# A change to a kernel

A Trainium2 kernel in raw Bass. Each change is traced through the code before it is run; then its result is given, and at the end why.

## The inputs

From the reference program:

~~~python
D_MODEL = 1024
BATCH = 1
SEQ = 256
DEPTH = 2
N_MIXERS = 2
N_A_LAYERS = (DEPTH + 1) // 2
N_B_LAYERS = DEPTH // 2
RMS_EPS = 1e-6
RWKV_HEAD = 64
RWKV_HEADS = D_MODEL // RWKV_HEAD
LORA_DECAY = 64
LORA_AAA = 64
LORA_GATE = 160
RWKV_GN_EPS = 64e-5
N_SHIFT = 6
RET_HEADS = 4
RET_QK = D_MODEL // RET_HEADS
RET_V = 2 * RET_QK
RET_CHUNK = 128
ROPE_BASE = 10000.0
D_FF = 2816
N_EXPERTS = 8
TOP_K = 2
D_FF_EXPERT = 3584
kernel_name = "hybrid_rwkv7_retnet_moe"
_drawn_inputs = setup_inputs
def setup_inputs(seed: int = 0) -> dict:
    key = jax.random.key(seed)
    ks = iter(jax.random.split(key, 48))
    D = D_MODEL
    NA, NB = N_A_LAYERS, N_B_LAYERS
    H, N = RWKV_HEADS, RWKV_HEAD
    def nrm(shape, scale):
        return jax.random.normal(next(ks), shape, jnp.float32) * scale
    def uni(shape, lo, hi):
        return jax.random.uniform(next(ks), shape, jnp.float32, lo, hi)
    inp = {}
    inp["x"] = nrm((BATCH, SEQ, D), 1.0)
    inp["norm_mix"] = 1.0 + nrm((DEPTH, D), 0.02)
    inp["norm_ffn"] = 1.0 + nrm((DEPTH, D), 0.02)
    inp["norm_final"] = 1.0 + nrm((D,), 0.02)
    inp["a_mu"] = uni((NA, N_SHIFT, D), 0.0, 1.0)
    inp["a_wr"] = nrm((NA, D, D), D ** -0.5)
    inp["a_wk"] = nrm((NA, D, D), D ** -0.5)
    inp["a_wv"] = nrm((NA, D, D), D ** -0.5)
    inp["a_wo"] = nrm((NA, D, D), D ** -0.5)
    inp["a_w0"] = uni((NA, D), -6.0, 1.0)
    inp["a_w1"] = nrm((NA, D, LORA_DECAY), D ** -0.5)
    inp["a_w2"] = nrm((NA, LORA_DECAY, D), 0.1 * LORA_DECAY ** -0.5)
    inp["a_a0"] = nrm((NA, D), 0.1)
    inp["a_a1"] = nrm((NA, D, LORA_AAA), D ** -0.5)
    inp["a_a2"] = nrm((NA, LORA_AAA, D), 0.1 * LORA_AAA ** -0.5)
    inp["a_g1"] = nrm((NA, D, LORA_GATE), D ** -0.5)
    inp["a_g2"] = nrm((NA, LORA_GATE, D), LORA_GATE ** -0.5)
    inp["a_kk"] = 0.85 + nrm((NA, D), 0.05)
    inp["a_ka"] = 1.0 + nrm((NA, D), 0.05)
    inp["a_rk"] = nrm((NA, H, N), 0.1)
    inp["a_gn_w"] = 1.0 + nrm((NA, D), 0.02)
    inp["a_gn_b"] = nrm((NA, D), 0.02)
    inp["b_wq"] = nrm((NB, D, RET_HEADS * RET_QK), D ** -0.5)
    inp["b_wk"] = nrm((NB, D, RET_HEADS * RET_QK), D ** -0.5)
    inp["b_wv"] = nrm((NB, D, RET_HEADS * RET_V), D ** -0.5)
    inp["b_wg"] = nrm((NB, D, RET_HEADS * RET_V), D ** -0.5)
    inp["b_wo"] = nrm((NB, RET_HEADS * RET_V, D), (RET_HEADS * RET_V) ** -0.5)
    inp["f_w1"] = nrm((NA, D, D_FF), D ** -0.5)
    inp["f_w3"] = nrm((NA, D, D_FF), D ** -0.5)
    inp["f_w2"] = nrm((NA, D_FF, D), D_FF ** -0.5)
    inp["m_router"] = nrm((NB, D, N_EXPERTS), D ** -0.5)
    inp["m_w1"] = nrm((NB, N_EXPERTS, D, D_FF_EXPERT), D ** -0.5)
    inp["m_w3"] = nrm((NB, N_EXPERTS, D, D_FF_EXPERT), D ** -0.5)
    inp["m_w2"] = nrm((NB, N_EXPERTS, D_FF_EXPERT, D), D_FF_EXPERT ** -0.5)
    return inp
def setup_inputs(seed=0):
    import zlib
    import numpy as np
    out = dict(_drawn_inputs(seed))
    spreads = {}
    factors = {'norm_final': 2.992, 'a_w1': 4.64, 'a_w2': 4.962}
    for name, (base, spread) in spreads.items():
        noise = np.random.default_rng([zlib.crc32(name.encode()), seed]).standard_normal(out[name].shape)
        drawn = base * np.exp(spread * noise) if base else spread * noise
        out[name] = __import__('jax').numpy.asarray(drawn.astype(out[name].dtype))
    for name, factor in factors.items():
        out[name] = (out[name] * factor).astype(out[name].dtype)
    return out
~~~

## The kernel

This version passes the check below. Parts that the changes do not touch are left out, as marked.

~~~python
import math
from contextlib import ExitStack
import numpy as np
import concourse.bass as bass
from concourse import mybir
F32 = mybir.dt.float32
F32R = mybir.dt.float32r
I32 = mybir.dt.int32
ALU = mybir.AluOpType
ACT = mybir.ActivationFunctionType
AX = mybir.AxisListType
P = 128
D = 1024
T = 256
KT = D // P
# ... lines 16 to 18 left out
NH, HN = 16, 64
# ... lines 20 to 22 left out
LEVELS = 6
# ... lines 24 to 26 left out
NE = 8
# ... lines 28 to 97 left out
def build(nc, x, consts, qconsts, tabs, params, rows, rstream, pstream, mstream, out):
    ctx = ExitStack()
    with ctx:
        def sb(name, cols, dt=F32):
            return ctx.enter_context(nc.sbuf_tensor(name, [P, cols], dt))
        def sem(name):
            return ctx.enter_context(nc.semaphore(name))
        PAIR_COLS, WORK = PAIRS * 2 * UNIT, 25088
        with nc.sbuf_tensor("mem", [P, RING * UNIT + PAIR_COLS + WORK], F32) as mem:
# ... lines 107 to 120 left out
        ps = ctx.enter_context(nc.psum_tensor("ps", [P, 8, 512], F32))
        def slot(p):
            return mem[:, p * SLOT:(p + 1) * SLOT]
# ... lines 124 to 152 left out
        gtok = blk(14).rearrange("p (t d) -> p t d", t=TT)
        vtok_r = blk(15).rearrange("p (t d) -> p t d", t=TT)
        AR = blk(16, 2).rearrange("p (n c x t) -> p n c x t", n=NP, c=NC, x=2)
        ygT = fm(blk(16))
# ... lines 157 to 160 left out
        for n in (6, 10):
            whole = blk(n, 2)
            part = {k: whole[:, at:at + 1024] for k, at in (("W1", 0), ("W0", 2048), ("H", 3072))}
# ... lines 164 to 177 left out
        wo2 = blk(6, 2)
# ... lines 179 to 183 left out
        gsd0 = small[:, 208:224]
# ... lines 185 to 192 left out
        uT2 = [None] + [wk(a, 4096, "k x t", workr, k=KT, x=2) for a in (17408, 2048)]
# ... lines 194 to 255 left out
        s_wo = [sem(f"rwkv_output_weights_{c}") for c in range(2)]
# ... lines 257 to 281 left out
        s_pe = sem("projection_stored")
# ... lines 283 to 287 left out
        s_AR = sem("AR_ready")
# ... lines 289 to 291 left out
        s_cb = sem("gate_terms_ready")
        s_job = sem("core_bank_ready")
        s_jd = sem("core_stored_by_vector")
        s_ja = sem("core_stored_by_scalar")
        s_seed = [sem(f"inverse_seeds_ready_{i}") for i in range(2)]
        s_gm0 = sem("first_group_mean_ready")
# ... lines 298 to 303 stand in the diff
        s_ygT = sem("ygT_ready")
        s_acc = sem("block_output_ready")
        s_fh = sem("ffn_hidden_ready")
        s_fc = sem("ffn_low_columns_copied")
# ... lines 308 to 350 left out
        s_ma = sem("moe_act_ready")
        s_ye = sem("expert_output_stored")
        s_fin = sem("final_ready")
        s_fin0 = sem("first_final_tile_ready")
# ... lines 355 to 365 stand in the diff
            c, _, n = name[1:].partition(".")
            slot_of[name[0], int(c), int(n or 0)] = int(s)
        jobs = list(slot_of)
# ... lines 369 to 375 stand in the diff
            count.update({(j, who): n + 1 for n, j in enumerate(mine)})
        def stored(job):
            if job[0] == "G":
                return [(s_ygT, 2 * job[1] + 2)]
            return [(s_ja if who == "a" else s_jd, count[job, who]) for who in stores[job]]
        def made(job):
            return s_job, number[job] + 1
        def jbank(job, half=None):
            s = 2 * slot_of[job]
            if half is None:
                return ps[:, s:s + 2, :].rearrange("p b n -> p (b n)")
            return ps[:, s + half, :]
        def rows_at(half, flip):
# ... lines 389 to 396 stand in the diff
        rjobs += [("o", i, "d") for i in range(8)] + [("t", i, "d") for i in range(8)]
        rnum = {j[:2]: n for n, j in enumerate(rjobs)}
        rcount = {}
        for who in "ad":
# ... lines 401 to 415 left out
        def turned(n, k):
            return ps[:, (k % 4 if n == 3 else k) // 2, (k % 2) * T:(k % 2 + 1) * T]
# ... lines 418 to 423 left out
        def _(sp):
            for t in range(TT):
                sp.dma_start(hv[:, t, :], x[:, t, :]).then_inc(s_x[t], 16)
            for i in range(R_UNITS):
# ... lines 428 to 430 left out
                if i == KT:
                    sp.dma_start(lora1, rstream[0, :, 0:KT * 288]).then_inc(s_l1, 16)
                    sp.dma_start(lora2, rstream[0, :, KT * 288:KT * 288 + D]).then_inc(s_l2, 16)
                    sp.dma_start(gate2a, rstream[1, :, 0:D]).then_inc(s_l3, 16)
                    sp.dma_start(gate2b, rstream[1, 0:32, D:2 * D].unsqueeze(0).to_broadcast([4, 32, D])).then_inc(s_l3, 16)
# ... lines 436 to 444 left out
                sp.dma_start(r_unit(i).rearrange("p (c n) -> p c n", c=2),
                             rstream[w:w + 2, :, k * 512:(k + 1) * 512].rearrange("c p n -> p c n")
                             ).then_inc(s_ra[i % R_RING], 16)
            for c in range(2):
                if c:
# ... lines 450 to 456 stand in the diff
                    sp.wait_ge(s_acc, 3)
                sp.dma_start(unit(i), pstream[i]).then_inc(s_w[i % RING], 16)
            peeled = (PRE - RING) % RING
            for i in range(RING, RING + peeled):
# ... lines 461 to 496 left out
        def _(pool):
            chain = [0]
            def link(ins):
                chain[0] += 1
                ins.then_inc(p_step, 1)
                pool.wait_ge(p_step, chain[0])
# ... lines 503 to 511 left out
            nc.gpsimd.tensor_tensor(BKh[:, :, 0:NC - 1, :], BK.rearrange("p n c x t -> p n c (x t)")[:, :, 0:NC - 1, :],
                                    gC.rearrange("p (n c) -> p n c", c=NC)[:, :, 0:NC - 1].unsqueeze(3).to_broadcast(
# ... lines 514 to 518 left out
            nc.gpsimd.tensor_tensor(seeds, seeds, eye.unsqueeze(1).to_broadcast([P, 32, 64]),
                                    ALU.add).then_inc(s_seed[1], 1)
            pool.wait_ge(s_pz, 1)
            for c in range(NC):
# ... lines 523 to 527 left out
                nc.gpsimd.tensor_copy(UV[r0:r0 + 64, c], vtok_r[r0:r0 + 64, c // 2, :].rearrange(
                    "p (h v) -> p h v", h=NH)).then_inc(s_uv, 1)
# ... lines 530 to 533 left out
            v4 = vtok_r.rearrange("p t (h v) -> p (t h) v", h=NH)
            link(nc.gpsimd.tensor_tensor(v4, v4, bon.rearrange("p t h -> p (t h)").unsqueeze(2).to_broadcast(
                [P, TT * NH, HN]), ALU.mult))
            link(nc.gpsimd.tensor_tensor(vtok_r, vtok_r, gnb.unsqueeze(1).to_broadcast([P, TT, D]), ALU.add))
            nc.gpsimd.tensor_tensor(vtok_r, vtok_r, gtok, ALU.mult).then_inc(s_cb, 1)
            nc.gpsimd.tensor_tensor(gtok, gtok, gnw.unsqueeze(1).to_broadcast([P, TT, D]), ALU.mult).then_inc(s_cb, 1)
            y0 = yS[:, 0]
            y0f = y0.rearrange("p h v -> p (h v)")
            pool.wait_ge(s_gm0, 1)
            nc.gpsimd.tensor_tensor(y0, y0, gsum.unsqueeze(2).to_broadcast([P, NH, HN]), ALU.subtract).then_inc(s_gc0, 1)
# ... lines 544 to 553 stand in the diff
            nc.gpsimd.tensor_tensor(gdiag, ident.unsqueeze(1).to_broadcast([P, KT, P]),
                                    par[:, V_NF1 * KT:(V_NF1 + 1) * KT].unsqueeze(2).to_broadcast([P, KT, P]),
                                    ALU.mult).then_inc(s_gd4, 1)
            pool.wait_ge(s_zero, 16 * FILLS)
# ... lines 558 to 575 left out
        def _(a):
# ... lines 577 to 594 left out
            def norm_high(n, v, c):
                a.wait_ge(s_nt, turns_for(n, c))
                for k in range(4 * c, 4 * c + 4):
                    act_f(uT2[n][:, k, 0, :], turned(n, k), ACT.Copy, scale=vec(v, k)).then_inc(s_uTa, 1)
            def split(i):
# ... lines 600 to 602 left out
                act_f(pair(i)[0], unit(i), ACT.Copy).then_inc(s_hi, 1)
# ... lines 604 to 606 left out
            a.dma_start(gnw, rows[0:1, :].to_broadcast([P, D])).then_inc(s_q, 16)
            a.dma_start(gnb, rows[1:2, :].to_broadcast([P, D])).then_inc(s_q, 16)
# ... lines 609 to 611 left out
            def store(j, dst, q, function=ACT.Copy):
# ... lines 613 to 616 left out
            act_f(lor[0:64, :], b[0:64, 0:T], ACT.Tanh)
            act_f(lor[64:128, :], b[64:128, 0:T], ACT.Copy).then_inc(s_pe, 1)
            a.wait_ge(s_kkr, 1)
            act_f(sqT, kkT, ACT.Square).then_inc(s_sq, 1)
            act_f(sg1, take(J_G1)[:, 0:T], ACT.Sigmoid).then_inc(s_pe, 1)
            b = take(J_G1 + 1)
            for r in range(4):
                ins = act_f(sg2[32 * r:32 * r + 32, :], b[0:32, 0:T], ACT.Sigmoid)
# ... lines 625 to 629 left out
            for q in range(4):
                for j, dst, v in ((J_WA + 2 * q, dT, V_W0), (J_WA + 2 * q + 1, aT, V_A0)):
                    b = take(j)
                    for i in range(2):
                        k = 2 * q + i
                        ins = act_f(fm(dst)[:, k, :], b[:, i * T:(i + 1) * T], ACT.Sigmoid, bias=vec(v, k))
# ... lines 636 to 642 left out
            for q in range(4):
                b = take(J_G + q)
                act_f(gtok[:, q % 2, (q // 2) * 512:(q // 2 + 1) * 512], b, ACT.Copy).then_inc(s_pe, 1)
            for j in jobs:
                kind, c, n = j
                up = 64 * (1 - c % 2)
                if "a" in stores[j]:
                    a.wait_ge(*made(j))
                    if kind == "V":
                        act_f(vtok_r[:, c // 4, c % 4 * T:(c % 4 + 1) * T], jbank(j, 0)[:, 0:T], ACT.Copy).then_inc(s_ja, 1)
                    elif kind == "B":
                        act_f(BKT[:, 2 * c:2 * c + 2, 0:NC - 1, :].rearrange("p n c k -> p n (c k)"),
                              jbank(j).rearrange("p (n s) -> p n s", n=2)[:, :, 0:(NC - 1) * P], ACT.Copy).then_inc(s_ja, 1)
                    elif kind == "H":
                        act_f(sets[c]["H"].rearrange("p b n s -> p (b n s)"), jbank(j), ACT.Copy).then_inc(s_ja, 1)
                    elif kind == "X":
                        at = rows_at(0, c % 2)
                        act_f(Xst[at].rearrange("p n v -> p (n v)"), jbank(j, 0)[at, :], ACT.Copy).then_inc(s_ja, 1)
                    elif kind == "U":
                        act_f(UV[up:up + 64, c, 0::2, :], jbank(j, 0)[up:up + 64, :].rearrange("p (n v) -> p n v", n=NP),
                              ACT.Copy).then_inc(s_ja, 1)
                    elif kind == "Y":
# ... lines 665 to 672 stand in the diff
                          ACT.Square).then_inc(s_gq0, 1)
                    a.preload_act_table(ACT.Sqrt)
                if number[j] == gn_root_after or j == ("Y", 1, 0):
                    first = number[j] == gn_root_after
                    a.wait_ge(s_gv, 1 if first else 2)
                    act_f(gsd0 if first else gsd, gvar, ACT.Sqrt).then_inc(s_gs, 1)
# ... lines 679 to 688 left out
            def ffn_high(f):
                a.wait_ge(s_fa, f + 1)
                act_f(hTh[:, f, :], a32[:, f % 2, :], ACT.Copy).then_inc(s_fah, 1)
            a.wait_ge(s_nil, 1)
            for f in range(FT):
# ... lines 694 to 696 left out
                act_f(low2[:, f % 2], hidden_banks(f)[:, :, T:2 * T], ACT.Copy).then_inc(s_fc, 1)
# ... lines 698 to 704 left out
                if f % 2 and f // 2 < FILLS:
                    for rows_, done in ((sent, s_zero), (back, s_yw)):
                        n = (NI + 1) * P // FILLS
                        a.dma_start(rows_[f // 2 * n:(f // 2 + 1) * n, :].rearrange("(p i) (b d) -> p (i b) d", p=P, b=2),
                                    nil.unsqueeze(1).to_broadcast([P, 2 * n // P, 512])).then_inc(done, 16)
# ... lines 710 to 728 left out
            for j in rjobs:
                kind, i, who = j
                bank = ps[:, rnum[j[:2]] % 8, :]
                if kind == "o":
# ... lines 733 to 737 left out
                    act_f(osq, bank, ACT.Square, accum_out=rss[:, i:i + 1]).then_inc(s_oss, 1)
                    if i == 3:
                        o_deviation(0)
                elif kind in "vg":
# ... lines 742 to 747 left out
                    act_f(dst[:, i % 2, (i // 2) * 512:(i // 2 + 1) * 512], bank,
                          ACT.Copy if kind == "v" else ACT.Silu, scale=sd[:, 4 + i % 2:5 + i % 2]).then_inc(s_rA, 1)
                elif kind == "t":
                    t, kg = i // 4, i % 4
                    a.wait_ge(s_rj, rnum[j[:2]] + 1)
                    act_f(ogTh[:, 4 * kg:4 * kg + 4, t * P:(t + 1) * P], bank.rearrange("p (k s) -> p k s", k=4),
                          ACT.Copy).then_inc(s_rA, 1)
# ... lines 755 to 758 left out
            def split_first(i):
                a.wait_ge(s_w[i % RING], 16 * (i // RING + 1))
                act_f(pair(i)[0], unit(i), ACT.Copy).then_inc(s_hi, 1)
            def routing_gain(c):
                a.wait_ge(s_nt, turns_for(3, c))
                for k in (4 * c, 4 * c + 1):
                    act_f(uT3[:, k, :], turned(3, k), ACT.Copy, scale=vec(V_NF1, k)).then_inc(s_uTa, 1)
# ... lines 766 to 769 left out
            act_f(grow.rearrange("p (b n) -> p b n", b=2), ps[:, 2:4, :], ACT.Copy).then_inc(s_gr, 1)
# ... lines 771 to 778 left out
            a.dma_start(gfin, rows[2:3, :].to_broadcast([P, D])).then_inc(s_gf, 16)
            a.wait_ge(s_rr, 1)
            a.wait_ge(s_gm, 4)
            for t in range(TT):
                act_f(xn_[:, t, :], xn_[:, t, :], ACT.Copy, scale=sd[:, 6 + t:7 + t]).then_inc(s_xn, 1)
# ... lines 784 to 786 left out
            def gathered_high(before):
                for g in range(2):
                    a.wait_ge(s_xg, before + g + 1)
                    act_f(xeTh[:, 4 * g:4 * g + 4, :], ps[:, 2 + g, :].rearrange("p (k s) -> p k s", k=4),
                          ACT.Copy).then_inc(s_xh, 1)
            def store_output(items):
# ... lines 793 to 795 left out
                act_f(ysb[:, 512:1024], ps[:, 5, :], ACT.Copy).then_inc(s_ye, 1)
# ... lines 797 to 799 left out
            def item(e, last, first=False):
                def split_e(lo, hi):
                    for n in range(lo, hi):
# ... lines 803 to 805 left out
                        act_f(pair(i)[0], unit(i), ACT.Copy).then_inc(s_hi, 1)
                def act_high(i):
                    a.wait_ge(s_gp, e * FJ + (i + 1))
                    act_f(actTh[:, i % 2], ps[:, 6 + i % 2, :].rearrange("p (g s) -> p g s", g=4),
                          ACT.Copy).then_inc(s_ga, 1)
# ... lines 811 to 847 left out
            for c in range(2):
                a.wait_ge(s_lo6, c + 1)
                act_f(yh[:, c * 512:(c + 1) * 512], ps[:, 4 + c, :], ACT.Copy).then_inc(s_yh, 1)
# ... lines 851 to 860 left out
            act_f(xn_[:, 0, :], hg, ACT.Copy, scale=sd[:, 8:9]).then_inc(s_fin0, 1)
        @block.vector
        def _(v):
            chain = [0]
            V = nc.vector
            def link(ins):
                chain[0] += 1
                ins.then_inc(d_step, 1)
                v.wait_ge(d_step, chain[0])
# ... lines 870 to 920 left out
            def difference(k):
                v.wait_ge(s_u, k + 1)
                V.tensor_tensor(dxT[:, k, :], uP[:, k, 0:T], uP[:, k, 1:T + 1], ALU.subtract).then_inc(s_dx, 1)
            def mixed(n, k):
                v.wait_ge(s_dx, k + 1)
                V.scalar_tensor_tensor(out=mix[n][:, k, :], in0=dxT[:, k, :], scalar=vec(V_MU + n, k),
                                       in1=uP[:, k, 1:T + 1], op0=ALU.mult, op1=ALU.add).then_inc(s_mx[n], 1)
# ... lines 928 to 963 left out
            V.tensor_copy(gC.unsqueeze(2), gT.rearrange("p (c t) -> p c t", t=CH)[:, :, CH - 1:CH])
# ... lines 965 to 977 left out
            def group_norm(t, step):
                y = yS[:, t]
                yf = y.rearrange("p h v -> p (h v)")
                tmp = UV[:, 0]
                bc = lambda z: z.unsqueeze(2).to_broadcast([P, NH, HN])
                if step == 0:
                    for done in stored(("Y", t, 0)):
                        v.wait_ge(*done)
                    link(V.tensor_reduce(gsum, y, AX.X, ALU.add))
                    link(V.tensor_scalar(gsum, gsum, 1.0 / HN, None, ALU.mult))
# ... lines 988 to 991 left out
                elif step == 3:
                    link(V.tensor_reduce(gvar, tmp, AX.X, ALU.add))
                    V.tensor_scalar(gvar, gvar, 1.0 / HN, GN_EPS, ALU.mult, ALU.add).then_inc(s_gv, 1)
# ... lines 995 to 999 left out
                elif step == 6:
                    v.wait_ge(s_cb, 2)
                    link(V.tensor_tensor(yf, yf, gtok[:, t, :], ALU.mult))
                else:
                    V.tensor_tensor(yf, yf, vtok_r[:, t, :], ALU.add).then_inc(s_yg[t], 1)
            def first_group_norm(step):
                y = yS[:, 0]
                if step == 0:
                    for done in stored(("Y", 0, 0)):
                        v.wait_ge(*done)
                    link(V.tensor_reduce(gsum, y, AX.X, ALU.add))
                    V.tensor_scalar(gsum, gsum, 1.0 / HN, None, ALU.mult).then_inc(s_gm0, 1)
                elif step == 1:
                    v.wait_ge(s_gq0, 1)
                    link(V.tensor_reduce(gvar, UV[:, 0], AX.X, ALU.add))
                    V.tensor_scalar(gvar, gvar, 1.0 / HN, GN_EPS, ALU.mult, ALU.add).then_inc(s_gv, 1)
                else:
# ... lines 1017 to 1022 stand in the diff
                if "d" in stores[j] and kind != "S":
                    v.wait_ge(*made(j))
                if kind == "Z":
                    V.tensor_copy(bon[:, c, :], jbank(j)[:, 0:16]).then_inc(s_jd, 1)
                elif kind == "Q":
                    V.tensor_tensor(Qm[c][:, 8 * n:8 * n + 8, :], jbank(j).rearrange("p (h t) -> p h t", h=8),
                                    qc[:, Q_MASK:Q_MASK + P].unsqueeze(1).to_broadcast([P, 8, P]),
                                    ALU.mult).then_inc(s_jd, 1)
                elif kind in "MN":
                    V.tensor_tensor(sets[c]["flat"]["W0" if kind == "M" else "H"], jbank(j).rearrange("p (x s) -> p x s", s=64),
# ... lines 1033 to 1036 left out
                elif kind == "W":
                    if j == ("W", 1, 1):
                        v.wait_ge(s_z, 1)
                    V.tensor_tensor(sets[c]["flat"][f"W{n % 2}"], jbank(j).rearrange("p (x s) -> p x s", s=64),
# ... lines 1041 to 1043 left out
                elif kind == "H" and n == LEVELS:
                    V.scalar_tensor_tensor(out=sets[c]["flat"]["H"], in0=jbank(j).rearrange("p (x s) -> p x s", s=64), scalar=0.5,
                                           in1=wide(Q_HALF, 16), op0=ALU.mult, op1=ALU.add).then_inc(s_jd, 1)
                elif kind == "X":
                    at = rows_at(1, c % 2)
                    V.tensor_copy(Xst[at].rearrange("p n v -> p (n v)"), jbank(j, 1)[at, :]).then_inc(s_jd, 1)
                elif kind == "U":
                    up = 64 * (1 - c % 2)
                    V.tensor_copy(UV[up:up + 64, c, 1::2, :],
                                  jbank(j, 1)[up:up + 64, :].rearrange("p (n v) -> p n v", n=NP)).then_inc(s_jd, 1)
                elif kind == "S":
                    new, b3 = St[c], jbank(j, 0).rearrange("p (n v) -> p n v", n=NP)
                    v.wait_ge(*made(j))
                    if c == 0:
                        V.tensor_copy(new, b3).then_inc(s_jd, 1)
                    else:
                        V.tensor_tensor(new, St[3], b3, ALU.add).then_inc(s_jd, 1)
                    if c < NC - 2:
                        g = gC.rearrange("p (n c) -> p n c", c=NC)[:, :, c + 1:c + 2].to_broadcast([P, NP, 64])
                        v.wait_ge(s_jd, count[j, "d"])
                        link(V.tensor_tensor(St[3], new, g, ALU.mult))
                elif kind == "G":
                    V.tensor_copy(ygT[:, 4:8, c * P:(c + 1) * P],
                                  jbank(j, 1).rearrange("p (k s) -> p k s", k=4)).then_inc(s_ygT, 1)
                if number[j] in gn_after:
                    for step in gn_after[number[j]]:
                        first_group_norm(step)
                elif j == ("Y", 1, 0):
                    for step in range(GN_STEPS):
# ... lines 1073 to 1089 left out
            for f in range(FT):
# ... lines 1091 to 1093 left out
                V.tensor_tensor(both2[:, f % 2], low2[:, f % 2], hidden_banks(f)[:, :, 0:T], ALU.add).then_inc(s_ft, 1)
# ... lines 1095 to 1099 left out
                V.tensor_tensor(both2[:, f % 2], both2[:, f % 2], rrow.unsqueeze(1).to_broadcast([P, 2, T]),
# ... lines 1101 to 1120 left out
            for z in (tab[:, 0:T], tab[:, T:2 * T]):
                link(V.tensor_tensor(z, z, rrow, ALU.mult))
            both = lambda a: tab[:, a:a + T].unsqueeze(1).to_broadcast([P, 2, T])
            for j in rjobs:
# ... lines 1125 to 1127 left out
                bank = ps[:, rnum[j[:2]] % 8, :]
# ... lines 1129 to 1248 left out
            over, order, jump = rw(256, NE), rw(264, NE), rw(296, NE)
# ... lines 1250 to 1389 left out
        def _(pe):
            owed = []
            def M(*args, **kw):
                ins = nc.tensor.matmul(*args, **kw)
                if owed:
                    ins.then_inc(owed.pop(), 1)
                return ins
# ... lines 1397 to 1453 left out
            for k in range(KT):
                for m, n in enumerate((MW, MA)):
                    pe.wait_ge(s_mx[n], k + 1)
                    ins = M(b[64 * m:64 * m + 64, 0:T], l1[:, k, 64 * m:64 * m + 64], mix[n][:, k, :],
                            start=(k == 0), stop=(k == KT - 1))
            ins.then_inc(s_pj, 1)
            for m in range(2):
                b = job(J_G1 + m)
                for k in range(KT):
                    pe.wait_ge(s_mx[MG], k + 1)
                    ins = M(b[0:32 if m else P, 0:T], l1[:, k, 128 + P * m:256 + 32 * m], mix[MG][:, k, :], start=(k == 0),
# ... lines 1465 to 1471 left out
            def receptance(half, first):
                banks = [job(first + i) for i in range(2)]
                for k in range(KT):
                    w = arrived(R_RING + k)
                    pe.wait_ge(s_mx[MR], k + 1)
                    for i in range(4):
                        f = 4 * half + i
                        ins = M(banks[i // 2][:, (i % 2) * T:(i % 2 + 1) * T], w[:, f * P:(f + 1) * P], mix[MR][:, k, :],
                                start=(k == 0 and i % 2 == 0), stop=(k == KT - 1), skip_group_check=True)
                        if k == KT - 1 and i % 2:
                            ins.then_inc(s_pj, 1)
                    if half and k < KT - 1:
# ... lines 1484 to 1487 left out
            for q in range(4):
                pair_of = [job(J_WA + 2 * q + m) for m in range(2)]
                for i in range(2):
                    k = 2 * q + i
                    for m in range(2):
                        r = slice(64 * m, 64 * m + 64)
                        ins = M(pair_of[m][:, i * T:(i + 1) * T], lora2[r, k * P:(k + 1) * P], lor[r, :], start=True, stop=True)
# ... lines 1495 to 1502 left out
                M(banks[q], sg1[:, t * P:(t + 1) * P], gate2a[:, n * 512:(n + 1) * 512], start=True, stop=False)
            for q in range(4):
                t, n, r = q % 2, q // 2, slice(32 * q, 32 * q + 32)
                M(banks[q], sg2[r, t * P:(t + 1) * P], gate2b[r, n * 512:(n + 1) * 512], start=False,
# ... lines 1507 to 1513 stand in the diff
                        turn(*between)
                    ins = M(ps[:, 4 + q, :], ygT[:, k, t * P:(t + 1) * P], w[:, k, :], start=(k == 0),
                            stop=(k == KT - 1))
# ... lines 1517 to 1524 left out
            rows_of = lambda hd: slice(64 * (hd % 2), 64 * (hd % 2) + 64)
            def four_corners(job, left, right):
                for p_ in range(NP):
                    for odd, i in ((0, 0), (1, 1), (0, 1), (1, 0)):
                        r = rows_at(odd, 0)
                        ins = M(jbank(job, odd)[rows_at(odd, i), p_ * 64:(p_ + 1) * 64], left(i, odd, r, p_),
                                right(i, odd, r, p_), start=True, stop=True)
                return ins
            def state_part(job):
                slot_free(job)
                pair_of = [c for c in (2 * job[1], 2 * job[1] + 1) if c]
                wait_stored(("S", pair_of[-1] - 1, 0))
                for p_ in range(NP):
                    for c in pair_of:
                        for x_ in range(2):
                            r, o = rows_of(x_), slice(64 * (c % 2), 64 * (c % 2) + 64)
                            M(jbank(job, x_)[o, p_ * 64:(p_ + 1) * 64], AR[r, p_, c, 1, :], St[c - 1][r, p_, :],
                              start=(p_ == 0), stop=False, skip_group_check=True)
            for j in jobs:
                kind, c, n = j
                if j == ("G", 1, 0):
                    pe.wait_ge(s_ygT, 2)
                    wait_stored(("X", 3, 0))
                    mixer_output(0)
                    wait_stored(("U", 3, 0))
# ... lines 1550 to 1552 left out
                if kind != "Y":
                    slot_free(j)
                if kind == "V":
                    t, m = c // 4, c % 4
                    for k in range(KT):
                        w = arrived(2 * R_RING + k)
                        pe.wait_ge(s_mx[MV], k + 1)
                        ins = M(jbank(j, 0)[:, 0:T], mix[MV][:, k, t * P:(t + 1) * P], w[:, m * T:(m + 1) * T],
                                start=(k == 0), stop=(k == KT - 1))
                elif kind == "B":
                    if c == 0:
                        pe.wait_ge(s_BKh, 1)
                    for i in range(2):
                        for x_ in range(NC - 1):
                            ins = nc.tensor.transpose(jbank(j, i)[:, x_ * P:(x_ + 1) * P], BKh[:, 2 * c + i, x_, :], ident)
                elif kind == "Z":
                    pe.wait_ge(s_z, 1)
                    for p_ in range(NP):
                        ins = M(jbank(j)[:, 2 * p_:2 * p_ + 2], fm(rT)[:, p_, c * P:(c + 1) * P],
                                qc[:, Q_SEL:Q_SEL + 2], start=True, stop=True)
                elif kind == "Q":
                    if (c, n) == (0, 0):
                        pe.wait_ge(s_AR, 3)
                    for q in range(4):
                        p_ = 4 * n + q
                        for x_ in range(2):
                            r = rows_of(x_)
                            ins = M(jbank(j, x_)[:, q * P:(q + 1) * P], BK[r, p_, c].rearrange("p x t -> p (x t)"),
# ... lines 1581 to 1588 left out
                elif kind in "WH":
                    if n == 1:
                        pe.wait_ge(s_seed[c], 1)
                    else:
                        wait_stored(("W", c, n - 1))
                        wait_stored(("H", c, n - 1))
                    H_ = lambda i, odd, r, p_: sets[c]["H"][r, odd ^ i, p_, :]
                    W_ = lambda i, odd, r, p_: sets[c][f"W{(n - 1) % 2}"][r, odd ^ i, p_, :]
                    ins = four_corners(j, H_, W_) if kind == "W" else four_corners(j, W_, H_)
                elif kind == "X":
                    wait_stored(("Q", c, 0))
                    wait_stored(("Q", c, 1))
                    pe.wait_ge(s_uv, c + 1)
                    for hd in range(NH):
                        to, p_ = rows_at(hd % 2, c % 2), hd // 2
                        ins = M(jbank(j, hd % 2)[to, p_ * 64:(p_ + 1) * 64], Qm[c][:, place(hd), 0:64], UV[:, c, hd, :],
                                start=(p_ == 0), stop=(c == 0), skip_group_check=True)
                    if c:
                        wait_stored(("S", c - 1, 0))
                        for hd in range(NH):
                            to, r, p_ = rows_at(hd % 2, c % 2), rows_of(hd), hd // 2
                            ins = M(jbank(j, hd % 2)[to, p_ * 64:(p_ + 1) * 64], AR[r, p_, c, 0, :], St[c - 1][r, p_, :],
                                    start=False, stop=True, skip_group_check=True)
                elif kind == "U":
                    up = slice(64 * (1 - c % 2), 64 * (1 - c % 2) + 64)
                    if c == NC - 1:
                        state_part(("Y", 1, 0))
                    wait_stored(("H", c // 2, LEVELS))
                    wait_stored(("X", c, 0))
                    for hd in range(NH):
                        r, p_ = rows_at(hd % 2, c % 2), hd // 2
                        ins = M(jbank(j, hd % 2)[up, p_ * 64:(p_ + 1) * 64], sets[c // 2]["H"][r, hd % 2, p_, :],
                                Xst[r, p_, :], start=True, stop=True)
                elif kind == "S":
                    wait_stored(("U", c, 0))
                    if c == 0:
                        wait_stored(("B", 3, 0))
                    for hd in range(NH):
                        r, p_ = rows_of(hd), hd // 2
                        ins = M(jbank(j, 0)[r, p_ * 64:(p_ + 1) * 64], BKT[:, p_, c, r], UV[:, c, hd, :],
                                start=True, stop=True)
                elif kind == "Y":
                    if c == 0:
                        state_part(j)
                    wait_stored(("U", 2 * c + 1, 0))
                    for hd in range(NH):
                        p_ = hd // 2
                        for i in range(2):
                            o = slice(64 * i, 64 * i + 64)
                            ins = M(jbank(j, hd % 2)[o, p_ * 64:(p_ + 1) * 64], Qm[2 * c + i][:, place(hd), 64:128],
# ... lines 1639 to 1645 stand in the diff
                ins.then_inc(s_job, 1)
            mixer_output(2, tiles=range(6, KT))
            pe.wait_ge(s_ygT, 4)
            mixer_output(1)
# ... lines 1650 to 1656 left out
            for f in range(FT):
# ... lines 1658 to 1660 left out
                order = [(i, k) for i in range(2) for k in range(KT)]
                if f == 0:
                    order = [(i, 4 * c + k) for c in range(2) for i in range(2) for k in range(4)]
                for i, k in order:
                    if f == 0 and (i, k) == (1, 0):
                        turn(1, 1, 1)
                    if f == 0 and i == 0 and k >= 4:
                        u_tile(1, k)
# ... lines 1669 to 1678 stand in the diff
                w = split_unit(U_W2 + f // 2, "g n", g=2)
                pe.wait_ge(s_fal, f + 1)
                return M3(ps[:, 4 + 2 * c + t, :], parts((hTh, hTl), f, slice(t * P, (t + 1) * P)),
                          parts(w, f % 2, slice(c * 512, (c + 1) * 512)),
                          start=(f == 0), stop=(f == FT - 1), skip_group_check=True)
# ... lines 1684 to 1699 left out
            uT_ = (uT2[2][:, :, 0, :], uT2[2][:, :, 1, :])
            for j in rjobs:
# ... lines 1702 to 1705 left out
                bank = ps[:, n % 8, :]
                if n >= 8:
                    pe.wait_ge(*rstored(rjobs[n - 8][:2]))
                if kind in "qk":
                    w = split_unit((U_Q if kind == "q" else U_K) + i, "k y n", k=KT, y=2)
                    order = [(y, k) for y in range(2) for k in range(KT)]
                    if n == 0:
                        order = [(y, 4 * c + k) for c in range(2) for y in range(2) for k in range(4)]
                    if n == 7:
                        pe.wait_ge(s_rd, 1)
                    for y, k in order:
# ... lines 1717 to 1722 left out
                        ins = M3(bank[:, y * T:(y + 1) * T], parts(w, k, y), parts(uT_, k),
                                 start=(k == 0 and (n > 0 or y == 0)), stop=(k == KT - 1), skip_group_check=True)
                    owed.append(s_pu)
                elif kind in "vg":
                    if i % 2:
                        ins = None
                    else:
                        u0 = (U_V if kind == "v" else U_G) + i
                        pe.wait_ge(*rstored(rjobs[n - 7][:2]))
                        for half in range(2):
# ... lines 1733 to 1816 left out
            def router(t, c):
                for k in range(4 * c, 4 * c + 4):
                    ins = M(ps[:, 3, 8 * t:8 * t + 8], uT3[:, k, t * P:(t + 1) * P],
                            par[:, P_ROUTER + 8 * k:P_ROUTER + 8 * k + 8], start=(k == 0 and t == 0), stop=(k == KT - 1),
                            skip_group_check=True)
# ... lines 1822 to 1840 left out
            M(ps[:, 7, 40:48], ones, m0, start=False, stop=True, skip_group_check=True).then_inc(s_cum, 1)
# ... lines 1842 to 1854 left out
            def item(e, last, first=False):
# ... lines 1856 to 1858 left out
                def hidden(j, i, done):
                    for half in range(2):
                        if first and j == 0 and i == 0:
                            pe.wait_ge(s_xl, half + 1)
# ... lines 1863 to 1943 left out
            for c in range(2):
# ... lines 1945 to 1952 left out
                for _, t, bank in mine:
                    M(ps[:, bank, :], hotT[:, t * P:(t + 1) * P], yl[:, cs], start=False, stop=True).then_inc(s_last, 1)
def kernel(**inputs):
# ... lines 1956 to 1972 left out
    rstream = np.concatenate([lora] + [cols(g[n][0]) for n in ("a_wk", "a_wr", "a_wv", "a_wo")])
# ... lines 1974 to 2003 left out
~~~

## The check

Each version is built for the chip and then run in the instruction-level simulator with its race detector on. The run must end, and the outputs must be finite and agree with the reference within bounds. A version can fail by a data race, a semaphore race, a deadlock, NaN or inf, wrong values, a read of memory that it has not written, or a refusal by the build. The simulator fills memory that was never written with NaN and refuses most reads of bytes that still belong to an earlier tile.

## Change 1, to the kernel above

~~~diff
--- before.py
+++ after.py
@@ -298,6 +298,7 @@
         s_gc0 = sem("first_group_centred")
         s_gq0 = sem("first_group_squared")
         s_gr0 = sem("first_group_reciprocal_root_ready")
+        s_gg0 = sem("first_group_gated")
         s_gv = sem("group_variance_ready")
         s_gs = sem("group_root_ready")
         s_yg = [sem(f"gated_y_ready_{t}") for t in range(TT)]
@@ -355,11 +356,10 @@
         s_fr5 = sem("final_reciprocal_root_ready")
         s_out = sem("output_written")
         J_K, J_T1, J_G1, J_SS, J_RA, J_WA, J_RB, J_G, J_END = 0, 4, 5, 7, 11, 13, 21, 23, 27
-        order = """V0:2 M0:0 N0:1 V1:3 M1:2 N1:0 V2:1
-                   W0.1:3 H0.1:2 V3:0 W1.1:1 W0.2:3 V4:2 H0.2:0 Q0.0:1 V5:3 W0.3:2 H1.1:0 H0.3:1 V6:3 W1.2:2 V7:0
-                   H1.2:1 W0.4:3 Q0.1:2 H0.4:0 B2:1 W1.3:3 W0.5:2 H1.3:0 H0.5:1 Z0:3 Z1:2 H0.6:0
-                   X0:1 Q1.0:3 B0:2 U0:0 B1:1 B3:3 W1.4:2 Q1.1:0 S0:1 Q2.1:3 H1.4:2 X1:0 W1.5:1 H1.5:3 U1:2
-                   Q2.0:0 H1.6:1 S1:3 Y0:2 X2:0 Q3.0:1 U2:3 Q3.1:2 S2:0 X3:2 U3:3 Y1:0 G0:1 G1:1"""
+        order = """V0:2 V1:0 M0:1 N0:3 M1:2 Q0.1:0 V2:1 N1:3 W0.1:2 H0.1:1 V3:0 W0.2:3 H0.2:2 V4:1 W0.3:0 H0.3:3
+                   V5:2 W0.4:1 H0.4:0 W1.1:3 H1.1:2 Z0:1 Z1:0 V6:3 W1.2:2 V7:1 W0.5:0 Q0.0:3 B2:2 Q1.1:1 H0.5:0
+                   B1:3 X0:2 H1.2:1 H0.6:0 B3:3 W1.3:2 B0:1 U0:0 H1.3:3 Q1.0:2 S0:1 W1.4:0 H1.4:3 X1:2 Q2.0:1
+                   U1:0 W1.5:3 H1.5:2 Y0:1 Q2.1:0 S1:3 Q3.0:2 H1.6:1 X2:0 Q3.1:3 U2:2 S2:1 X3:2 U3:3 G0:1 Y1:0 G1:1"""
         slot_of = {}
         for word in order.split():
             name, _, s = word.partition(":")
@@ -369,7 +369,7 @@
         number = {j: n for n, j in enumerate(jobs)}
         before = {j: next((i for i in reversed(jobs[:n]) if slot_of[i] == slot_of[j]), None) for n, j in enumerate(jobs)}
         first_in = (J_G + 3, J_G + 4, J_WA + 8, J_RB + 2)
-        stores = {j: "ad" if j[0] in "XUG" else "a" if j[0] in "VBY" or j[0] == "H" and j[2] < LEVELS else "d" for j in jobs}
+        stores = {j: "ad" if j[0] in "XU" or j == ("G", 1, 0) else "a" if j[0] in "VBYG" or j[0] == "H" and j[2] < LEVELS else "d" for j in jobs}
         count = {}
         for who in "ad":
             mine = [j for j in jobs if who in stores[j] and j[0] != "G"]
@@ -389,8 +389,8 @@
             at = 64 * (half ^ flip)
             return slice(at, at + 64)
         GN_STEPS = 8
-        gn_after = {number["Y", 0, 0]: (0,), number["S", 2, 0]: (1, 2)}
-        gn_square_after = number["U", 2, 0]
+        gn_after = {number["Y", 0, 0]: (0,), number["U", 2, 0]: (1,), number["S", 2, 0]: (2,)}
+        gn_square_after = number["Y", 0, 0]
         gn_root_after = number["U", 2, 0]
         rjobs = [("q", i, "d") for i in range(RH)] + [("k", i, "d") for i in range(RH)]
         rjobs += [("s", i, "d") for i in range(RH)] + [("v", i, "a") for i in range(8)] + [("g", i, "a") for i in range(8)]
@@ -450,7 +450,9 @@
                     sp.wait_ge(*made(("U", 1, 0)))
                 else:
                     sp.wait_ge(*made(("V", 7, 0)))
-                sp.dma_start(wo2 if c else slot(0), rstream[8 + c]).then_inc(s_wo[c], 16)
+                for q in range(8):
+                    qs = slice(q * 512, (q + 1) * 512)
+                    sp.dma_start((wo2 if c else slot(0))[:, qs], rstream[8 + c, :, qs]).then_inc(s_wo[c], 16)
             sp.wait_ge(s_ygT, 4)
             for i in (0, 1, 4, 5, 2, 3):
                 if i == 2:
@@ -544,10 +546,11 @@
             pool.wait_ge(s_gc0, 1)
             pool.wait_ge(s_cb, 2)
             pool.wait_ge(s_gq0, 1)
-            link(nc.gpsimd.tensor_tensor(y0f, y0f, gtok[:, 0, :], ALU.mult))
+            nc.gpsimd.tensor_tensor(y0f, y0f, gtok[:, 0, :], ALU.mult).then_inc(s_gg0, 1)
+            pool.wait_ge(s_gg0, 1)
             pool.wait_ge(s_gr0, 1)
-            link(nc.gpsimd.tensor_tensor(y0, y0, gsd0.unsqueeze(2).to_broadcast([P, NH, HN]), ALU.mult))
-            nc.gpsimd.tensor_tensor(y0f, y0f, vtok_r[:, 0, :], ALU.add).then_inc(s_yg[0], 1)
+            link(nc.gpsimd.tensor_tensor(y0[:, 0:8], y0[:, 0:8], gsd0[:, 0:8].unsqueeze(2).to_broadcast([P, 8, HN]), ALU.mult))
+            nc.gpsimd.tensor_tensor(y0f[:, 0:512], y0f[:, 0:512], vtok_r[:, 0, 0:512], ALU.add).then_inc(s_yg[0], 1)
             pool.wait_ge(s_id, 16)
             pool.wait_ge(s_c, 16)
             pool.wait_ge(s_rj, rnum["o", 7] + 1)
@@ -665,8 +668,9 @@
                         act_f(yS[:, c].rearrange("p (n x) v -> p x n v", x=2),
                               jbank(j).rearrange("p (x n v) -> p x n v", x=2, n=NP), ACT.Copy).then_inc(s_ja, 1)
                     elif kind == "G":
-                        act_f(ygT[:, 0:4, c * P:(c + 1) * P], jbank(j, 0).rearrange("p (k s) -> p k s", k=4),
-                              ACT.Copy).then_inc(s_ygT, 1)
+                        for half in range(2 - c):
+                            act_f(ygT[:, 4 * half:4 * half + 4, c * P:(c + 1) * P],
+                                  jbank(j, half).rearrange("p (k s) -> p k s", k=4), ACT.Copy).then_inc(s_ygT, 1)
                 if number[j] == gn_square_after:
                     a.wait_ge(s_gc0, 1)
                     act_f(UV[:, 0].rearrange("p h v -> p (h v)"), yS[:, 0].rearrange("p h v -> p (h v)"),
@@ -1017,6 +1021,12 @@
                     v.wait_ge(s_gs, 1)
                     v.wait_ge(s_gc0, 1)
                     rsqrt(gvar, gsd0, gsum, s_gr0)
+                    v.wait_ge(s_gr0, 1)
+                    v.wait_ge(s_gg0, 1)
+                    yf = y.rearrange("p h v -> p (h v)")
+                    link(V.tensor_tensor(y[:, 8:16], y[:, 8:16], gsd0[:, 8:16].unsqueeze(2).to_broadcast([P, 8, HN]), ALU.mult))
+                    v.wait_ge(s_cb, 2)
+                    V.tensor_tensor(yf[:, 512:1024], yf[:, 512:1024], vtok_r[:, 0, 512:1024], ALU.add).then_inc(s_yg[0], 1)
             wide = lambda at, n: qc[:, at:at + 64].unsqueeze(1).to_broadcast([P, n, 64])
             for j in jobs:
                 kind, c, n = j
@@ -1507,7 +1517,7 @@
                   stop=True).then_inc(s_pj, 1)
             def mixer_output(q, between=None, tiles=range(KT)):
                 c, t = q // 2, q % 2
-                pe.wait_ge(s_wo[c], 16)
+                pe.wait_ge(s_wo[c], 128)
                 w = (wo2 if c else slot(0)).rearrange("p (k n) -> p k n", k=KT)
                 for k in tiles:
                     if k == 5 and between:
@@ -1639,7 +1649,7 @@
                                     UV[:, 2 * c + i, hd, :], start=(p_ == 0 and c == 0 and i == 0), stop=True,
                                     skip_group_check=True)
                 elif kind == "G":
-                    pe.wait_ge(s_yg[c], 1)
+                    pe.wait_ge(s_yg[c], 2 - c)
                     yf = yS[:, c].rearrange("p h v -> p (h v)")
                     for k in range(KT):
                         ins = nc.tensor.transpose(jbank(j, k // 4)[:, k % 4 * P:(k % 4 + 1) * P], yf[:, k * P:(k + 1) * P], ident)
@@ -1669,10 +1679,10 @@
                     if f == 1 and (i, k) == (1, 0):
                         root_row(1)
                     bank = hidden_banks(f)[:, i, :]
-                    M(bank, w[0][:, k, i, :], uT2[1][:, k, :, :].rearrange("p x t -> p (x t)"), start=(k == 0),
-                      stop=False, skip_group_check=True)
-                    ins = M(bank[:, 0:T], w[1][:, k, i, :], uT2[1][:, k, 0, :], start=False, stop=(k == KT - 1),
-                            skip_group_check=True)
+                    for part in ((0, 1), (1, 0))[k % 2]:
+                        ins = M(bank[:, 0:(2 - part) * T], w[part][:, k, i, :],
+                                uT2[1][:, k, 0:2 - part, :].rearrange("p x t -> p (x t)"),
+                                start=(k == 0 and part == 0), stop=(k == KT - 1), skip_group_check=True)
                 ins.then_inc(s_fh, 1)
                 owed.append(s_pu)
             def ffn_output(f, c, t):
~~~

### Trace

1. The hunks in the diff's order.
 - A new semaphore `s_gg0`.
 - A new `order` string, which changes job order and PSUM slots (slot s is banks 2s and 2s+1).
 - `stores`: G0 becomes "a", G1 stays "ad".
 - `gn_after` becomes Y0:(0,), U2:(1,), S2:(2,). `gn_square_after` moves from U2 to Y0.
 - The `wo2`/`slot(0)` load becomes 8 DMAs per `c`, on `s_wo[c]`.
 - Pool gates `y0f` and increments `s_gg0`, then finishes only heads 0 to 7 and increments `s_yg[0]`.
 - Scalar's G branch loops `range(2 - c)` over `ygT` and increments `s_ygT`.
 - Vector step 2 gains the work on heads 8 to 15 and increments `s_yg[0]`.
 - `mixer_output` waits for 128. PE's G job waits for `s_yg[c]` at `2 - c`.
 - The FFN hidden matmuls alternate their part order.

2. Weight loads. Eight DMAs of 512 columns cover 4096 columns, each adding 16, so the total is 128. `pe.wait_ge(s_wo[c], 128)` asks for the full count. The Trainium skill's DMA page says an intermediate value does not tell which bytes landed; the full sum here needs every increment of all eight. The view `(k n)` with k=8 over D=1024 columns would need 8192 columns if slot(0) holds [P, 8, 1024]. Do 8 × 512 = 4096 columns cover it? `wo2 = blk(6, 2)` is two blocks, and `whole = blk(n, 2)` has parts at 3072 of length 1024, so it is 4096 columns. `w[:, k, :]` feeds a 512-column bank, so k=8 gives n=512. The eight slices cover it exactly.

3. The FFN parts. k=0 runs (0, 1): part 0 has `start=True` over 512 columns, part 1 adds over 256. k=1 runs (1, 0): part 1 writes columns 0:256, part 0 columns 0:512, both with `start=False`. k=7 runs (1, 0) with stop on both. Does the reversed order leave a stale sum? Every column had its bit set at k=0, so all later ones accumulate. The sums are the same up to order, and `ins` is the last matmul of k=7.

4. The first group norm, semaphore by semaphore. At Y0, Scalar stores Y0 and waits `s_gc0`. Vector at Y0 waits for that store and increments `s_gm0`. Pool waits `s_gm0`, centres `y0` and increments `s_gc0`. Is there a cycle? Among the jobs, Pool's earlier visible work rests on M1, N1, V and Z jobs, and M1, N1, V7, Z0 and Z1 all precede Y0 in the order, so no printed line closes one. Some Pool waits are left out.

5. Scalar's square overwrites `UV[:, 0]` at Y0 now, earlier than before. PE readers of `UV[:, 0]` are X0, S0 and Y0. S0 precedes Y0 in the new order, and Scalar has passed `made(Y0)`. The Trainium skill's TensorE page says matmuls complete in program order, so those reads are finished.

6. Root: Vector at U2 waits `s_gq0` and increments `s_gv`. Scalar at U2 waits `s_gv` at 1 and increments `s_gs`. Vector at S2 waits `s_gs`. U2 precedes S2, and Vector's U2 share needs nothing Scalar does after `s_gv`.

7. The split finish. Pool writes `y0[:, 0:8]` and columns 0:512; Vector writes heads 8:16 and columns 512:1024. Vector waits `s_gr0`, `s_gg0` and `s_cb` at 2 before its reads, and `link` orders its multiply before its add. Pool waits its own `s_gg0`, then `s_gr0`. Each adds one to `s_yg[0]`, and PE waits for 2, so both halves are finished. Tile 1 keeps its single increment and waits for 1.

8. Now the G jobs. The order ends `S2:1 X3:2 U3:3 G0:1 Y1:0 G1:1`. G0 has slot 1, banks 2 and 3, and its predecessor there is S2. Scalar for c=0 runs `range(2)`: half 0 into `ygT[:, 0:4, 0:128]`, half 1 into `ygT[:, 4:8, 0:128]`, two increments. For c=1 it runs half 0 only. So Vector is meant to store only G1's half 1.

9. Does Vector skip G0? Its loop reads:
 `if "d" in stores[j] and kind != "S": v.wait_ge(*made(j))`
 and then the chain over `kind`, ending in `elif kind == "G":` with `V.tensor_copy(ygT[:, 4:8, c * P:(c + 1) * P], jbank(j, 1)...).then_inc(s_ygT, 1)`.
 The only thing `stores` guards is the wait. The G branch tests no `stores` entry and no `c`, and the diff does not touch it. Is there a `continue` between `kind, c, n = j` and the guard? The hunk ends at old line 1022 and the printed text resumes at 1023 with the guard, so none fits. The printed lines from `elif kind == "H" and n == LEVELS` (1044) to `for step in range(GN_STEPS)` (1072) are contiguous by count.

10. Follow G0 on Vector. `stores[G0]` is "a", so no `made(G0)` wait is issued. The last such wait is `made(U3)`, `s_job` at `number[U3] + 1`. G0 comes after U3 on PE. Vector therefore reads bank 3, all 128 partitions, while PE's G0 may not have begun or may be writing it.

11. Could another wait order them? PE before G0 waits for `s_yg[0]` at 2 and for `stored(S2)`. Both come from Vector instructions at S2, before X3, U3 and the stray copy. Nothing makes PE wait for the stray copy, and nothing makes the copy wait for PE's transposes into `jbank(j, 1)`. This is an unordered PSUM read and write, and the Trainium skill's PSUM page also makes it a bank collision if they coincide.

12. Further effects. Vector and Scalar both write `ygT[:, 4:8, 0:128]` with no order. `s_ygT` receives three increments for G0, so `wait_ge(s_ygT, 2)` can be met by the stray one plus Scalar's first, and 4 can be met early. Those waits come later than G0's transposes.

13. Weighing. The split norm and the chunked loads close on printed waits. Vector's unguarded G0 copy is certain to be issued, and its bank 3 read is unordered with PE's transposes on every schedule. The race on bank 3 is met before the ambiguous `s_ygT` waits and before any wrong output is compared. The forecast is a data race, with a semaphore race as the next candidate.

Verdict before the run: it fails with a data race (chance of passing: 4 in 100).

### Result

The version failed with a data race.

~~~text
RaceCondition: Single-core race (core 0)
READ(mem) without proper synchronization with prior op WRITE(mem) which is DVE instruction #102, but this READ is only synchronized with DVE instructions through #101.
Prior Instruction I-2326 : DVE TensorTensor wait:S[projection_stored]>=23 out=[dt.float32@mem_set+45120:[[49664, 128], [128, 32], [1, 64]]] in=[dt.float32@mem_set+22528:[[49664, 128], [1, 2048]], dt.float32@mem_set+34816:[[49664, 128], [1, 2048]]] op=AluOpType.mult  update:S[AR_ready]++1
Current Instruction I-4231 :  PE Matmult wait:S[core_stored_by_scalar]>=2 out=[dt.float32@ps_set:[[4096, 128], [1, 128]]] in=[dt.float32@mem_set+47104:[[49664, 64], [1, 128]], dt.float32@mem_set+14336:[[49664, 64], [1, 128]]] start_tensor_calc=True stop_tensor_calc=True tile_size=(64, 128) tile_position=(0, 0) 
~~~

## Trying a fix

DVE #102 writes 32 blocks of 64 columns from 45120, the `x=1` part of `AR`, and increments `AR_ready`. PE reads 47104 = 45056 + 4 * 512: `AR` for `p_` 4, chunk 0. It writes column 0 of `ps` and waits for two scalar stores, V0 and V1, so it is the first matmul of Q0.1 in slot 0. Only `(c, n) == (0, 0)` waits for `s_AR` at 3. The new `order` puts Q0.1 before Q0.0, so the wait comes too late. The repair must place it before the first Q job; moving it keeps the new order. A second dependence on the old arrangement is step 9's: Vector's G branch still copies G0 although `stores` gives G0 to Scalar. It needs the same `stores` test as its wait.

~~~diff
--- before.py
+++ after.py
@@ -1073,5 +1073,5 @@
                         v.wait_ge(s_jd, count[j, "d"])
                         link(V.tensor_tensor(St[3], new, g, ALU.mult))
-                elif kind == "G":
+                elif kind == "G" and "d" in stores[j]:
                     V.tensor_copy(ygT[:, 4:8, c * P:(c + 1) * P],
                                   jbank(j, 1).rearrange("p (k s) -> p k s", k=4)).then_inc(s_ygT, 1)
@@ -1582,5 +1582,5 @@
                                 qc[:, Q_SEL:Q_SEL + 2], start=True, stop=True)
                 elif kind == "Q":
-                    if (c, n) == (0, 0):
+                    if (c, n) == (0, 1):
                         pe.wait_ge(s_AR, 3)
                     for q in range(4):
~~~

Q0.1 is now the first Q job and takes the full `s_AR` count before reading `AR`; every later Q job follows it on PE. G0 gets exactly two `s_ygT` increments, both from Scalar, and G1 brings the count to four. S0 is covered for B0 because Scalar stores U0 after B0. The remaining risk is storage: Q0.1 is stored earlier than before, and `Qm[0]` may share bytes with something whose layout is left out. Chance of passing: 77 in 100.

The patched version passed the check.

The run confirms that both edits together pass; the patched version was not run on a chip. The wait cures the reported race and keeps the new order. The `stores` test also stops the stray G0 copy, but no run tested it alone. "Only `(c, n) == (0, 0)`" holds for the printed Q branch. The fixed pair breaks if another Q job comes first and no other wait already covers its read of `AR`. B's `s_BKh` wait has the same form: `c == 0`, though B2 runs first. B2 came first among the B jobs in the old order too. In both orders PE waits for `s_seed[1]` before B2, and in Pool's code that increment stands after the write of `BKh`.

## Why change 1 failed

The rule comes from PE's Q branch: its one printed `s_AR` wait covers the other Q jobs only through PE's program order, so it has to stand before whichever Q job comes first, unless another wait already covers that job. The old order ran `Q0.0` before `Q0.1`, so that wait stood before every Q read of `AR`.

The second rule comes from Vector's loop: where `stores` gives some jobs of a kind to another engine, the branch that copies that kind out of PSUM needs the same `stores` test as the wait in front of it, or a condition that picks the same jobs, as `n == LEVELS` does for H. Before the change both G jobs were "ad", so the wait was always issued.

The Trainium skill's architecture page says engines run in parallel and synchronize only through semaphores, so a chip could read stale `AR` too (not run).

The trace in hindsight. The outcome was right by another cause. No step compared the new order with PE's `s_AR` wait, tied to `(c, n) == (0, 0)`; step 1 only noted that it "changes job order".
Step 11 is false in "Both come from Vector instructions at S2": one of the two `s_yg[0]` increments is Pool's.
Step 7 is inexact in placing Vector's `s_cb` wait "before its reads": the wait stands after the multiply and before the add, and the add is what reads `vtok_r`.
Step 13 takes bank 3 as the fault met first; PE reached the unguarded `Q0.1` long before `G0`.
Steps 8 to 12 describe a second fault that stands in the printed code (not run by itself). The patched version does not have it, since its branch also tests `"d" in stores[j]`.
Step 4 leaned on Pool waits that are left out. The failing result says nothing of the gate split or the weight loads; the patched version's pass fits their closing.

To carry over. When a job order string changes, list every wait guarded by one job's index and check that this job still comes first among all jobs that read the guarded buffer, or that another wait already covers each reader ahead of it.
